# A change to a kernel

A Trainium2 kernel in raw Bass. Each change is traced through the code before it is run; then its result is given, and at the end why.

## The inputs

From the reference program:

~~~python
D_MODEL = 1024
BATCH = 1
SEQ = 1024
DEPTH = 1
HEAD = 64
RMS_EPS = 1e-6
A_WIDTH = D_MODEL
A_HEADS = A_WIDTH // HEAD
DECAY_LORA = 64
ICL_LORA = 64
GATE_LORA = 128
VRES_LORA = 32
A_COLS = 3 * A_WIDTH + DECAY_LORA + ICL_LORA + GATE_LORA
A_SPLITS = (A_WIDTH, 2 * A_WIDTH, 3 * A_WIDTH, 3 * A_WIDTH + DECAY_LORA, 3 * A_WIDTH + DECAY_LORA + ICL_LORA)
GN_EPS = 64e-5
DILATION_GROUPS = ((128, 1), (512, 4), (2048, 16))
B_HEADS_PER_GROUP = 4
B_HEADS = B_HEADS_PER_GROUP * len(DILATION_GROUPS)
B_WIDTH = B_HEADS * HEAD
B_OUT = B_HEADS_PER_GROUP * HEAD
B_COLS = 3 * B_WIDTH
DIL_BLOCK = 128
ROPE_THETA = 10000.0
C_WIDTH = D_MODEL
C_GROUPS = 8
C_CHUNK = 128
C_COLS = 2 * C_WIDTH
LN_EPS = 1e-5
N_BRANCHES = 3
GATE_COLS = N_BRANCHES * D_MODEL
IN_COLS = A_COLS + B_COLS + C_COLS + GATE_COLS
IN_SPLITS = (A_COLS, A_COLS + B_COLS, A_COLS + B_COLS + C_COLS)
N_GROUPS = 4
EXPERTS_PER_GROUP = 8
N_EXPERTS = N_GROUPS * EXPERTS_PER_GROUP
TOP_K = 2
~~~

The reference program's inputs, by name, type and shape:

~~~text
x: float32 [1, 1024, 1024]
norm_mix: float32 [1, 1024]
w_in: float32 [1, 1024, 10752]
mu_a: float32 [1, 3328]
w_decay0: float32 [1, 1024]
w_decay2: float32 [1, 64, 1024]
a0: float32 [1, 1024]
a2: float32 [1, 64, 1024]
g2: float32 [1, 128, 1024]
k_k: float32 [1, 1024]
k_a: float32 [1, 1024]
r_k: float32 [1, 16, 64]
lnx_w: float32 [1, 1024]
lnx_b: float32 [1, 1024]
vres_mu: float32 [0, 32]
vres_w1: float32 [0, 1024, 32]
vres_w2: float32 [0, 32, 1024]
vres_b: float32 [0, 1024]
sgu_ln_w: float32 [1, 1024]
sgu_ln_b: float32 [1, 1024]
sgu_ws: float32 [1, 8, 128, 128]
sgu_bs: float32 [1, 8, 128]
gate_b: float32 [1, 3, 1024]
w_pa: float32 [1, 1024, 1024]
w_pb: float32 [1, 256, 1024]
w_pc: float32 [1, 1024, 1024]
w_out: float32 [1, 1024, 1024]
norm_ffn: float32 [1, 1024]
router_grp: float32 [1, 1024, 4]
router_grp_b: float32 [1, 4]
router_exp: float32 [1, 1024, 32]
router_exp_b: float32 [1, 32]
moe_w1: float32 [1, 32, 1024, 512]
moe_w3: float32 [1, 32, 1024, 512]
moe_w2: float32 [1, 32, 512, 1024]
norm_final: float32 [1024]
~~~

## The kernel

This version passes the check below. Parts that the changes do not touch are left out, as marked.

~~~python
from contextlib import ExitStack
import concourse.bass as bass
from concourse import mybir
import numpy as np
F32 = mybir.dt.float32
I32 = mybir.dt.int32
U32 = mybir.dt.uint32
U8 = mybir.dt.uint8
ALU = mybir.AluOpType
ACT = mybir.ActivationFunctionType
AX = mybir.AxisListType
ds = bass.ds
P = 128
T = 1024
D = 1024
KT = D // P
NT = T // P
HALF = 512
HEAD = 64
A_WIDTH = D
# ... lines 21 to 30 left out
SIDE_STEPS = len(SIDE_WIDE)
LEAD_UNITS = 2
# ... lines 33 to 39 stand in the diff
B_GROUP_HEADS = 4
B_OUT = B_GROUP_HEADS * HEAD
B_WIDTH = 3 * B_OUT
B_COLS = 3 * B_WIDTH
C_WIDTH = D
IN_COLS = A_COLS + B_COLS + 2 * C_WIDTH + 3 * D
# ... lines 46 to 55 left out
FF = D // 2
# ... lines 57 to 59 left out
STATIC_HALVES = 2
STATIC = len(STATIC_EXPERTS)
TOP = STATIC
WHOLE = 13
SMALL = N_EXPERTS - WHOLE
UNITS = WHOLE - STATIC_HALVES // 2 + (SMALL + 1) // 2
TOP_HALF = 2 * UNITS - 1
# ... lines 67 to 73 stand in the diff
GAIN_SLOT = 9
PE_TILES = (0, 2, 4, 6)
def unit_order():
# ... lines 77 to 79 left out
    halves = [((WHOLE + 2 * j, WHOLE + 2 * j + 1), WHOLE - shared + j) for j in range(SMALL // 2)]
    def mixed(span):
        return [unit for two in zip(halves[span], wholes[span]) for unit in two]
    middle = (len(halves) + 1) // 2
    top = [((TOP,), TOP - shared), ((N_EXPERTS - 1, TOP), UNITS - 1)]
    first = [(tuple(range(STATIC_HALVES)), 0)] + [((r,), r - shared) for r in range(STATIC_HALVES, STATIC)]
    return first + mixed(slice(0, middle)) + top + mixed(slice(middle, None))
# ... lines 87 to 91 left out
ROWS = {}
# ... lines 93 to 147 left out
        self.sem, self.names, self.lead, self.seen = sem, names, lead, 0
# ... lines 149 to 154 left out
    def after(self, name, i=0):
        return (i + self.lead) * len(self.names) + self.names.index(name) + 1
# ... lines 157 to 159 left out
    def sb(self, name, shape, dt=F32):
        return self.ctx.enter_context(self.nc.sbuf_tensor(f"{self.tag}_{name}", shape, dt))
    def ps(self, name, shape, dt=F32):
        return self.ctx.enter_context(self.nc.psum_tensor(f"{self.tag}_{name}", shape, dt))
    def sem(self, name):
        if self.cleared_later is not None:
            self.cleared_later.append(self.nc.alloc_semaphore(f"{self.tag}_{name}"))
            return self.cleared_later[-1]
        return self.ctx.enter_context(self.nc.semaphore(f"{self.tag}_{name}"))
# ... lines 169 to 172 left out
def norm_block(nc, k, x, table_rows, ident_d, hT, table, ident, xt, diag, junk, stat, warm, blank, rows, pp, next_loads, next_clears, next_products):
# ... lines 174 to 182 left out
    turned = k.sem("norm_turned")
    prow = pp[:, 4, 0:N_ROWS]
    def bank2(b):
        return pp[:, b:b + 2, :].rearrange("p a n -> p (a n)")
    with nc.Block() as block:
        @block.sync
        def _(sp):
            for t in range(NT):
                sp.dma_start(xt[t], x[t * P:(t + 1) * P, :]).then_inc(x_in[t], 16)
# ... lines 192 to 197 left out
        def _(act):
            act.dma_start(rows, table_rows).then_inc(rows_in, 16)
            act.dma_start(ident[:, :], ident_d).then_inc(ident_in, 16)
            act.wait_ge(warm_in, 1)
            act.activation(warm[:, 1:2], warm[:, 0:1], ACT.Sqrt).then_inc(warm_out, 1)
            def square(t):
# ... lines 204 to 206 left out
                act.activation(junk, xt[t], ACT.Square, accum_out=stat[:, t, 0:1]).then_inc(squares, 1)
# ... lines 208 to 219 left out
        def _(dve):
            def move(t):
                dve.wait_ge(turned, t + 1)
# ... lines 223 to 225 left out
            def scale(t):
                dve.wait_ge(squares, t + 1)
                dve.tensor_scalar(stat[:, t, 1:2], stat[:, t, 0:1], 1.0 / D, RMS_EPS, ALU.mult, ALU.add).then_inc(mean, 1)
                dve.wait_ge(roots, t + 1)
                dve.reciprocal(stat[:, t, 2:3], stat[:, t, 2:3]).then_inc(rstd, 1)
                dve.wait_ge(rstd, t + 1)
                if t >= 2:
                    dve.wait_ge(turned, t - 1)
                if t == 0:
                    dve.wait_ge(ident_in, 16)
                dve.tensor_scalar(diag[t % 2], ident[:, :], stat[:, t, 2:3], None, ALU.mult).then_inc(scaled, 1)
# ... lines 237 to 246 left out
        def _(pe):
# ... lines 248 to 252 left out
            pe.transpose(prow, rows, ident[0:N_ROWS, 0:N_ROWS]).then_inc(table_t, 1)
            for t in range(NT):
# ... lines 255 to 260 left out
                mm.then_inc(turned, 1)
# ... lines 262 to 266 left out
def phase_rwkv(nc, pp, x, table_rows, w_in, w_decay2, a2, g2, cd, hT, table, ident, ya_d, z_channel, z_token, blocks_g, blocks_t, blocks_n, w0, spare_w, w0_in, w1, w1_in, qkv_mm, TS):
    marks = []
    with ExitStack() as ctx:
# ... lines 270 to 315 left out
        cleared = k.sem("cleared")
# ... lines 317 to 342 left out
        PM = sems("pe", "w a v kk rk g var gram turn Z0 X4 T4 N4 X5 N5 UT ER LY S Y")
        PA = sems("act", "k r v sig icl sq P Pinv root yroot yq TT Z0 U LY")
# ... lines 345 to 348 left out
        first = ROWS["w_decay0"][0]
# ... lines 350 to 355 left out
        def bank2(b):
            return pp[:, b:b + 2, :].rearrange("p a n -> p (a n)")
        def units(b):
            return pp[:, b, :].rearrange("p (m n) -> p m n", n=CH)
# ... lines 360 to 399 left out
        def early(p, g):
            return g == 1 and p + 2 < PAIRS
# ... lines 402 to 449 left out
        def first_loads(sp):
# ... lines 451 to 457 left out
            sp.wait_ge(cleared, 1)
# ... lines 459 to 461 left out
        def first_clears(pool):
            pool.memset(lw[:, :, :], 0.0).then_inc(cleared, 1)
# ... lines 464 to 476 left out
        xt = [flat[:, t * D:(t + 1) * D] for t in range(NT - 1)]
# ... lines 478 to 551 left out
        def _(pe):
# ... lines 553 to 738 left out
            def turn(p, j):
                if j == 0:
                    pe.wait_ge(PV["Kh"], p + 1)
                    pe.wait_ge(PV["Bh"], p + 1)
                    pe.wait_ge(PV["vadd"], p + 1)
                    if p:
                        pe.wait_ge(PV["Sf"], STATES * p)
                if p + j == 0:
                    pe.wait_ge(side_dve, summed(LEAD_UNITS - 1, "C22"))
                if j == 1 and p and early(p - 1, 1):
                    pe.wait_ge(side_copied, copied(LEAD_UNITS + 2 * p, "x"))
                elif j == 1 and p:
                    pe.wait_ge(side_dve, summed(LEAD_UNITS + 2 * p - 1, "C22"))
                elif j == 1:
                    pe.wait_ge(side_copied, copied(LEAD_UNITS - 1, "C21"))
                if j >= 2:
                    pe.wait_ge(PA["TT"], 8 * p + j - 1)
                for a, x in enumerate((at, Kh, v, Bh)):
                    mm = pe.transpose(pp[:, turn_bank(j), a * P:(a + 1) * P], x[:, j * P:(j + 1) * P], ident[:, :])
                mm.then_inc(PM["turn"], 1)
# ... lines 759 to 968 left out
        def _(act):
# ... lines 970 to 979 left out
            for h in range(2):
                for j in range(2):
                    act.wait_ge(lora_mm, 2 * h + j + 1)
                    act.activation(half(lo[:, j, :], h), pp[:, LORA_BANK[h][j], :], ACT.Copy, scale=lom[:, j:j + 1]).then_inc(lora_act, 1)
# ... lines 984 to 988 left out
            def shifted_k(p):
# ... lines 990 to 992 left out
                act.activation(scr[:, 1:T], kx[:, 0:T - 1], ACT.Copy, scale=column(MU_K, p)).then_inc(PA["k"], 1)
            def shifted_r(p):
# ... lines 995 to 997 left out
                act.activation(scr[:, 1:T], r_of(p)[:, 0:T - 1], ACT.Copy, scale=column(MU_R, p)).then_inc(PA["r"], 1)
            def shifted_v(p, h):
                act.wait_ge(PV["radd"], 2 * p + 2)
                act.wait_ge(PM["v"], 2 * p + h + 1)
                act.activation(half(v, h), pp[:, V_BANK[h], :], ACT.Copy, scale=rest(MU_V, p)).then_inc(PA["v"], 1)
                n = HALF - h
                act.activation(scr[:, h * HALF + 1:h * HALF + 1 + n], pp[:, V_BANK[h], 0:n], ACT.Copy,
                               scale=column(MU_V, p)).then_inc(PA["v"], 1)
# ... lines 1006 to 1018 left out
            def crossed_square(dst, src, scale, done):
                rows = slice(0, P)
                act.activation(half(dst, 0), half(src, 0), ACT.Square, scale=scale[rows] if scale is not None else 1.0).then_inc(done, 1)
                for r in range(2):
                    rows, other = slice(r * CH, (r + 1) * CH), slice((1 - r) * CH, (2 - r) * CH)
                    act.activation(half(dst[other], 1), half(src[rows], 1), ACT.Square,
                                   scale=scale[rows] if scale is not None else 1.0).then_inc(done, 1)
            def squares(p):
                if p:
                    act.wait_ge(PM["turn"], 8 * p)
                act.wait_ge(PV["kadd"], 2 * p + 2)
                crossed_square(sq, kx, column(K_K, p), PA["sq"])
            def decays(p):
                act.wait_ge(PV["cs"], p + 1)
                act.activation(pinv[:, :], cs[:, :], ACT.Exp, scale=DECAY_SCALE).then_inc(PA["Pinv"], 1)
                act.wait_ge(PA["Pinv"], p + 1)
                act.activation(pw[:, :], cs[:, :], ACT.Exp, scale=-DECAY_SCALE).then_inc(PA["P"], 1)
# ... lines 1036 to 1113 left out
            def turned(p, j):
                act.wait_ge(PM["turn"], 8 * p + j + 1)
# ... lines 1116 to 1123 left out
            def chunks(p, g):
# ... lines 1125 to 1141 left out
                act.activation(LY[:, :, :, :, :].rearrange("p c y j n -> p (c y j n)"), bank2(2), ACT.Copy).then_inc(PA["LY"], 1)
# ... lines 1143 to 1162 left out
            for p in range(PAIRS):
# ... lines 1164 to 1170 left out
                if p + 1 < PAIRS:
# ... lines 1172 to 1184 left out
                    act.wait_ge(PM["turn"], 8 * p + 8)
# ... lines 1186 to 1240 left out
        def _(dve):
# ... lines 1242 to 1309 left out
            def rates(p):
                dve.wait_ge(PA["icl"], 2 * p + 2)
                if p:
                    dve.wait_ge(PM["rk"], p)
                    dve.wait_ge(PM["turn"], 8 * p)
# ... lines 1315 to 1320 left out
            def keys(p):
                mix_shift("k", "kadd", kx, MU_K, p)
                dve.wait_ge(PV["kadd"], 2 * p + 2)
                if p:
                    dve.wait_ge(PM["turn"], 8 * p)
# ... lines 1326 to 1358 left out
                dve.tensor_tensor(kx[:, :], kx[:, :], pinv[:, :], ALU.mult).then_inc(PV["kt"], 1)
# ... lines 1360 to 1424 left out
            def variance(p):
                dve.wait_ge(PM["var"], p + 1)
                dve.tensor_scalar(y_out[:, :], bank2(0 if p + 1 < PAIRS else 5), 1.0 / HEAD, GN_EPS, ALU.mult, ALU.add).then_inc(PV["Yv"], 1)
# ... lines 1428 to 1465 left out
            def chunks(p, g, other):
# ... lines 1467 to 1475 left out
                dve.tensor_tensor(Xf[:, :, :], units(LEVEL_BANK[g]), over(lfold[:, 0, :], GM), ALU.mult).then_inc(PV["Xf"], 1)
# ... lines 1477 to 1481 left out
                for r in range(2):
                    dve.tensor_tensor(TN[:, r, ms, :], TN[:, r, ms, :], units(1 + r), ALU.add).then_inc(PV["TN"], 1)
# ... lines 1484 to 1497 left out
                for c2 in range(2):
                    for upper in range(2):
                        r, xs = 1 - c2, slice(upper * GM // 2, (upper + 1) * GM // 2)
                        dve.tensor_tensor(Xf[rows_of(c2), xs, :], TN[rows_of(r), r, ms, :][:, xs, :],
                                          units(1 + r)[rows_of(r if upper else c2), xs, :], ALU.add).then_inc(PV["N5"], 1)
# ... lines 1503 to 1617 left out
def phase_qkv(nc, pp, w_in, w_pc, w0, w0_in, z_u, z_v, ws, bs, ln_w, ln_b, cd, hT, ident, QK, VS, yC, y_extra, rows, w1, w1_in, mm_done, token_sums):
    with ExitStack() as ctx:
# ... lines 1620 to 1634 left out
        w_s = [k.sem(f"w_s{u}") for u in range(4)]
# ... lines 1636 to 1655 left out
        V = {n: k.sem(f"dve_{n}") for n in ("sin", "cos", "rot", "stats", "mean", "eps", "rstd", "norm", "w", "b", "bias", "out")}
        marks = {}
        block = ctx.enter_context(nc.Block())
        free = VS[:, :, :].rearrange("p t n -> p (t n)")
# ... lines 1660 to 1664 left out
        def bank2(b):
            return pp[:, b:b + 2, :].rearrange("p a n -> p (a n)")
# ... lines 1667 to 1679 left out
        def weights_landed(engine, n):
            if n > 1:
                engine.wait_ge(w_s[n % 4], 16 * (n // 4) + (16 if n % 4 > 1 else 0))
# ... lines 1683 to 1692 left out
            def after(name):
                dve.wait_ge(sums, marks[name])
# ... lines 1695 to 1786 left out
        def _(sp):
            def weights(n):
                sp.dma_start(tiles[n % 4], weight_columns(w_in, COL_B + n * P, P)).then_inc(w_s[n % 4], 16)
# ... lines 1790 to 1955 left out
    for group, first, count, windows, blk in SEGMENTS:
        tiles += [(group, first + i, windows, blk) for i in range(max(count, 1))]
    return tiles
def phase_attend(nc, cd, scratch, z_gate, w_pc, ya_d, QK, VS, ident, table, yA, yB, yC, mT, w_pa, w_pb, wp0, wp0_in, w0_in):
    with ExitStack() as ctx:
# ... lines 1961 to 1978 left out
        pp = k.ps("pp", [P, 8, HALF])
# ... lines 1980 to 1988 left out
        S = k.sem("scores")
        PT = k.sem("turned")
        PV = k.sem("weighted")
        A = {n: k.sem(f"act_{n}") for n in ("q", "e", "PT")}
        V = {n: k.sem(f"dve_{n}") for n in ("mask", "max", "m", "neg", "rden", "O")}
# ... lines 1994 to 2198 left out
            def link(ins):
                step[0] += 1
                ins.then_inc(CV, 1)
                dve.wait_ge(CV, step[0])
# ... lines 2203 to 2229 left out
def phase_merge(nc, z_gates, w_pa, w_pb, yA, yB, table, mT, w_out, wo, wo_in, wp0, wp0_in, spare):
    with ExitStack() as ctx:
# ... lines 2232 to 2240 left out
        pp = k.ps("pp", [P, 8, HALF])
        w_s = [wp0_in] + [k.sem(f"w_s{u}") for u in range(1, 4)]
# ... lines 2243 to 2246 left out
        V = k.sem("dve")
        block = ctx.enter_context(nc.Block())
        gate_b = ROWS["gate_b"][0]
        marks = {}
# ... lines 2251 to 2260 left out
        def _(dve):
# ... lines 2262 to 2266 left out
            def after(name):
                dve.wait_ge(V, marks[name])
            def weight_sums(q):
                a, b = 2 * q, 2 * q + 1
                s1, s2, s3, s4 = Ss[q % 2]
                dve.wait_ge(w_s[a % 4], 32 * (a // 4) + 32)
                dve.wait_ge(w_s[b % 4], 32 * (b // 4) + 32)
# ... lines 2274 to 2299 left out
            dve.wait_ge(w_s[0], 32)
# ... lines 2301 to 2346 left out
        def _(sp):
            def weights(q):
                for kt in (2 * q, 2 * q + 1):
# ... lines 2350 to 2352 left out
                    if kt:
                        sp.dma_start(wp[u][:, 0:KT, :], weight_columns(w_pa, kt * P, P)).then_inc(w_s[u], 16)
                        sp.dma_start(wp[u][:, KT:, :], weight_columns(w_pb, kt * P, P)).then_inc(w_s[u], 16)
# ... lines 2356 to 2371 left out
        def _(pe):
# ... lines 2373 to 2388 left out
            for q in range(Q):
                a, b = 2 * q, 2 * q + 1
                s1, s2, s3, s4 = Ss[q % 2]
                pe.wait_ge(w_s[a % 4], 32 * (a // 4) + 32)
# ... lines 2393 to 2407 left out
                pe.wait_ge(w_s[b % 4], 32 * (b // 4) + 32)
# ... lines 2409 to 2425 left out
def phase_out(nc, x, wr_g, wr_e, rb_g, rb_e, norm_ffn, cd, mT, wo, wo_in, free, ident, x2_d, h2_d, nf,
              slot_u, wts, unit_i, extra_i, tok_u, moe):
    with ExitStack() as ctx:
        k = Kit(nc, "out", ctx)
        NB = UNITS + MAX_EXTRA
# ... lines 2431 to 2437 stand in the diff
        junk = free[:, 6, :]
# ... lines 2439 to 2444 stand in the diff
        ef = k.sb("ef", [P, NT, 2])
        goh = k.sb("goh", [P, NT, N_GROUPS])
        em = k.sb("em", [P, NT, N_EXPERTS])
        O = moe["chosen"]
# ... lines 2449 to 2451 left out
        pp = moe["pp"]
        x_in = [k.sem(f"x_in{u}") for u in range(2)]
        in_s = k.sem("in_s")
        cleared = k.sem("cleared")
        x2_out = [k.sem(f"x2_out{u}") for u in range(2)]
        h2_out = [k.sem(f"h2_out{u}") for u in range(2)]
        proj = k.sem("proj")
        turned = k.sem("turned")
        logits = k.sem("logits")
        spotted = k.sem("spotted")
        first = k.sem("first")
        C = moe["routed"]
        A = k.steps("act", ["squares", "root"], 2)
        V = k.steps("dve", ["x2", "mean", "rstd", "h2", "hb", "logits"], 2)
        block = ctx.enter_context(nc.Block())
        marks, step = moe["marks"], moe["step"]
# ... lines 2468 to 2474 stand in the diff
            return ap.to_broadcast(shape)
        @block.vector
        def _(dve):
            V.start(dve)
            def link(ins, name=None):
                step[0] += 1
                marks[name] = step[0]
                ins.then_inc(C, 1)
                dve.wait_ge(C, step[0])
# ... lines 2484 to 2504 left out
            def residual(t):
# ... lines 2506 to 2508 left out
                dve.tensor_tensor(xt[u], bank2(2 * u), xt[u], ALU.add).then_inc(V.mark("x2"), 1)
                dve.wait_ge(A.sem, A.after("squares", t))
                dve.tensor_scalar(st[u][:, 1:2], st[u][:, 0:1], 1.0 / D, RMS_EPS, ALU.mult, ALU.add).then_inc(V.mark("mean"), 1)
# ... lines 2512 to 2521 stand in the diff
                dve.wait_ge(turned, t + 1)
                if t == 0:
# ... lines 2524 to 2526 left out
                dve.tensor_tensor(hb[u], bank2(4).rearrange("p (k n) -> p k n", k=KT),
# ... lines 2528 to 2531 left out
            def spot(t):
# ... lines 2533 to 2536 left out
                link(dve.tensor_tensor(halves_at[:, t, :, :], wide(cst["slot_back"][:, 0:HALF_SLOTS].unsqueeze(1), shape),
                                       wide(at[:, t, 0:STATIC:2].unsqueeze(2), shape), ALU.is_equal), f"halves{t}")
                link(dve.tensor_scalar(whole_at[:, t, :], cst["slot_back"][:, :], at[:, t, 1:2], None, ALU.is_equal), f"whole{t}")
            for t in range(NT):
                residual(t)
                if t:
                    spot(t - 1)
                logit(t)
# ... lines 2545 to 2551 stand in the diff
            sp.dma_start(xt[1], x[P:2 * P, :]).then_inc(x_in[1], 16)
            sp.wait_ge(cleared, 2)
# ... lines 2554 to 2558 left out
            for name in ROUTE_TABLES:
                sp.dma_start(cst[name][:, :], cd[name]).then_inc(in_s, 16)
            for t in range(NT):
                u = t % 2
                rows = slice(t * P, t * P + P)
# ... lines 2564 to 2570 stand in the diff
                    sp.dma_start(xt[u], x[(t + 2) * P:(t + 3) * P, :]).then_inc(x_in[u], 16)
            for u in range(2):
                sp.wait_ge(x2_out[u], 16 * NT // 2)
                sp.wait_ge(h2_out[u], 16 * NT // 2)
        @block.gpsimd
# ... lines 2576 to 2581 stand in the diff
            def project(t, h, kts):
                for kt in kts:
                    mm = pe.matmul(pp[:, 2 * (t % 2) + h, :], mT[:, kt, t * P:(t + 1) * P],
                                   wo[:, kt, h * HALF:(h + 1) * HALF], start=kt == 0, stop=kt == KT - 1)
                return mm
            def turn(t):
# ... lines 2588 to 2594 stand in the diff
                if t == 0:
                    pe.wait_ge(in_s, 16 * (5 + tables))
# ... lines 2597 to 2600 left out
            def earlier(dst, t):
                if t:
                    pe.wait_ge(C, marks[f"seen{t - 1}"])
                    pe.matmul(dst, cst["ones"][:, :], seen[:, t - 1, :], start=True, stop=False)
            def place(t):
                pe.wait_ge(C, marks[f"chosen{t}"])
# ... lines 2607 to 2615 stand in the diff
                project(t, 0, range(KT))
                if t >= 1:
                    turn(t - 1)
# ... lines 2619 to 2622 left out
                if t >= 2:
                    pe.wait_ge(C, marks[f"whole{t - 2}"])
# ... lines 2625 to 2633 stand in the diff
            pe.matmul(tot_col, seen[:, NT - 2, :], cst["ones"][:, 0:N_EXPERTS], start=True, stop=False)
# ... lines 2635 to 2640 stand in the diff
            A.start(act)
            for t in range(NT):
                u = t % 2
                act.wait_ge(V.sem, V.after("x2", t))
                act.wait_ge(A.sem, A.after("squares", t - 1))
                act.activation(junk, xt[u], ACT.Square, accum_out=st[u][:, 0:1]).then_inc(A.mark("squares"), 1)
                act.wait_ge(V.sem, V.after("mean", t))
                act.activation(st[u][:, 2:3], st[u][:, 1:2], ACT.Sqrt).then_inc(A.mark("root"), 1)
# ... lines 2649 to 2655 stand in the diff
    for n in range(len(RANKS) + 1):
        need = [(w, r, n) for w in ("w1", "w3") for r in RANKS[n]] if n < len(RANKS) else []
# ... lines 2658 to 2662 left out
    return loads, last
def phase_experts(nc, moe, w_d, h2_d, y_d, x2_d, x2, nf, ident, tok_u, unit_i, extra_i, slot_u, wts, norm_final, out, spare):
# ... lines 2665 to 2675 stand in the diff
        E, NB = N_EXPERTS, UNITS + MAX_EXTRA
        base, cap, shift, exc = (k.sb(name, [P, E]) for name in ("base", "cap", "shift", "exc"))
# ... lines 2678 to 2682 left out
        LG, g8, e8, tot_col = moe["LG"], moe["g8"], moe["e8"], moe["tot_col"]
        slot, nb = (k.sb(name, [P, 2, NT]) for name in ("slot", "nb"))
        cum = k.sb("cum", [P, NB + 1])
        cst, O, pos, tot = moe["lists"], moe["chosen"], moe["pos"], moe["tot"]
        table_pp, rank_pp = pp[:, 5, 0:NB + 1], pp[:, 3, 0:E]
        ramp, numbered = (spare[:, u, 0:2 * NT * (NB + 1)].rearrange("p (j t b) -> p j t b", j=2, t=NT) for u in range(2))
        hot = [yo[j][:, :].rearrange("p (t n) -> p t n", t=NT) for j in range(2)]
        C, marks, step = moe["routed"], moe["marks"], moe["step"]
        ids_set, placed, ranked, exps = (k.sem(n) for n in ("ids_set", "placed", "ranked", "exps"))
        xg, x_s, ring, w_s = moe["xg"], moe["x_s"], moe["ring"], moe["w_s"]
        y_s = [k.sem(f"y_s{u}") for u in range(2)]
        x2_in = k.sem("x2_in")
        turned, up1, up3, back, down = (k.sem(n) for n in ("turned", "up1", "up3", "back", "down"))
        xT_s, hid_s, hidT_s = (k.sem(n) for n in ("xT_s", "hid_s", "hidT_s"))
# ... lines 2697 to 2705 left out
        V = k.steps("more_dve", ["xT", "hid"], 2)
# ... lines 2707 to 2717 left out
        def bank2(b):
            return pp[:, b:b + 2, :].rearrange("p a n -> p (a n)")
        def summed_bank(t):
            return 2 * PE_TILES.index(t)
        def each(eng, body, end=None):
            eng.wait_ge(C, marks["listed"])
# ... lines 2724 to 2735 left out
        def weights(w, n, h):
            i = place[w, RANKS[n][h]]
            return ring[i % RING].rearrange("p (k n) -> p k n", k=KT if w != "w2" else FF // P), w_s[i % RING], 16 * (i // RING) + 16
# ... lines 2739 to 2741 left out
                pe.wait_ge(sem, value)
        @block.vector
# ... lines 2744 to 2750 stand in the diff
            def link(ins, name=None):
                step[0] += 1
                marks[name] = step[0]
                ins.then_inc(C, 1)
                dve.wait_ge(C, step[0])
            def wide(ap, shape):
                return ap.to_broadcast(shape)
            def ranks():
# ... lines 2759 to 2764 stand in the diff
                link(dve.tensor_copy(rank[:, :], rank_pp))
                link(dve.scalar_tensor_tensor(out=above[:, :], in0=rank[:, :], scalar=cst["token_ids"][:, 0:1], in1=cst["expert_ids"][:, :],
                                              op0=ALU.is_equal, op1=ALU.mult))
                link(dve.tensor_reduce(uf[:, :], above[:, :], AX.X, ALU.add))
                link(dve.tensor_copy(unit_i[:, :], uf[:, :]), "units")
# ... lines 2770 to 2818 left out
            def tokens():
                dve.wait_ge(placed, 1)
                link(dve.tensor_copy(cum[:, :], table_pp))
                link(dve.tensor_tensor(tok_u[:, 2:], cum[:, 2:NB], cum[:, 3:NB + 1], ALU.subtract), "tokens")
            def overflow_list():
                shape = [P, MAX_EXTRA, N_EXPERTS]
                ids, experts = moe["lists"]["extra_ids"], moe["lists"]["expert_ids"]
# ... lines 2826 to 2828 left out
                link(dve.tensor_tensor(xe, xe, experts[:, :].unsqueeze(1).to_broadcast(shape), ALU.mult))
                link(dve.tensor_reduce(xf[:, 0:MAX_EXTRA], xe, AX.X, ALU.add))
# ... lines 2831 to 2838 stand in the diff
                    dve.wait_ge(back, n)
                    if n >= 2:
                        dve.wait_ge(down, n - 1)
                    dve.tensor_copy(hidT[:, :, :].rearrange("p k s -> p (k s)"), pp[:, 4, :]).then_inc(hidT_s, 1)
                if n < N:
# ... lines 2844 to 2847 left out
                    dve.tensor_tensor(hid[:, :], pp[:, 3, :], act_h[:, :], ALU.mult).then_inc(hid_s, 1)
                    if n + 1 < N:
                        scale(n + 1)
                if n == 0:
# ... lines 2852 to 2854 left out
                    for i, t in enumerate(PE_TILES):
                        for j in range(2):
                            dve.tensor_scalar(diag[i][j], ident[:, :], wts[:, j, t:t + 1], None, ALU.mult).then_inc(spread, 1)
            V.start(dve)
            def body(i):
                dve.wait_ge(M.sem, M.after("turn", i))
                dve.tensor_tensor(xT[0][:, :, :], bank2(0).rearrange("p (k n) -> p k n", k=KT), nf_all, ALU.mult).then_inc(V.mark("xT"), 1)
                dve.wait_ge(M.sem, M.after("w3", i))
                dve.wait_ge(A.sem, A.after("silu", i))
                dve.tensor_tensor(hid[:, :], pp[:, 3, :], act_h[:, :], ALU.mult).then_inc(V.mark("hid"), 1)
# ... lines 2865 to 2874 left out
            def normalise(t):
# ... lines 2876 to 2879 left out
                dve.scalar_tensor_tensor(out=x2[:, t, :], in0=total, scalar=st[:, t, 3:4], in1=gain, op0=ALU.mult, op1=ALU.mult).then_inc(scaled, 1)
# ... lines 2881 to 2891 left out
            add(7)
            for t in (6, 7):
# ... lines 2894 to 2902 stand in the diff
                    continue
                if i >= RING:
                    sp.wait_ge(freed[loads[i - RING][0]], last_unit[loads[i - RING]] + 1)
                e = sp.value_load(unit_i[r:r + 1, 0:1], min_val=0, max_val=N_EXPERTS - 1)
                dst = ring[i % RING].rearrange("p (k n) -> p k n", k=KT if w != "w2" else FF // P)
                sp.dma_start(dst, w_d[w][ds(e, 1), :, :].rearrange("a (p k) n -> p (a k) n", p=P)).then_inc(w_s[i % RING], 16)
            for s in X2_SLOTS:
                last_use(sp, s)
            sp.dma_start(x2[:, :, :], x2_d.rearrange("(t p) n -> p t n", p=P)).then_inc(x2_in, 16)
# ... lines 2912 to 2923 left out
            for t in range(NT):
                sp.wait_ge(scaled, t + 1)
                sp.dma_start(out[t * P:(t + 1) * P, :], x2[:, t, :]).then_inc(stored, 16)
# ... lines 2927 to 2945 stand in the diff
                pool.wait_ge(Q.sem, Q.after("ix", i))
                pool.sem_inc(more_go, 1)
                pool.indirect_dma_start(xg[0][:, :], None, h2_d, bass.IndirectOffsetOnAxis(ap=ix[:, :], axis=0)).then_inc(more_x, 16)
# ... lines 2949 to 2952 left out
            for u in range(2):
                pool.wait_ge(y_s[u], 16 * ((N - u + 1) // 2))
            for t in range(NT):
                for j in range(2):
                    landed = last_in if (t, j) == (NT - 1, 1) else y_in[t]
                    pool.indirect_dma_start(gathered[t][j], None, y_d,
                                            bass.IndirectOffsetOnAxis(ap=slot_u[:, j, t:t + 1], axis=0)).then_inc(landed, 16)
# ... lines 2960 to 2968 stand in the diff
            def up(w, bank, done, n):
                landed(pe, w, n)
                many = len(RANKS[n])
                rows = P // many
                for kt in range(KT):
                    for h in range(many):
                        at = slice(h * rows, h * rows + rows)
                        mm = pe.matmul(pp[at, bank, :], xT[n % 2][:, kt, at], weights(w, n, h)[0][:, kt, :],
# ... lines 2977 to 2985 left out
            def lower(n):
# ... lines 2987 to 2992 left out
                for c in range(2):
                    for j in range(FF // P):
                        for h in range(many):
                            at = slice(h * rows, h * rows + rows)
# ... lines 2997 to 3006 stand in the diff
                    pe.wait_ge(C, marks[f"hot{j}"])
                    for t in range(NT):
                        mm = pe.matmul(table_pp, hot[j][:, t, :], numbered[:, j, t, :], start=j + t == 0, stop=j == 1 and t == NT - 1)
# ... lines 3010 to 3017 stand in the diff
                    if n:
                        pe.wait_ge(silu_s, n)
                    up("w1", 2, up1, n)
# ... lines 3021 to 3026 stand in the diff
                if n == 0:
                    number()
                if n:
                    lower(n - 1)
            pe.wait_ge(xT_s, N)
            pe.wait_ge(hid_s, N)
            pe.wait_ge(hidT_s, N)
            pe.wait_ge(copied, N)
            M.start(pe)
            def body(i):
# ... lines 3037 to 3039 left out
                mm.then_inc(M.mark("turn"), 1)
                pe.wait_ge(more_w, 32 * i + 32)
                pe.wait_ge(V.sem, V.after("xT", i))
# ... lines 3043 to 3049 left out
                pe.wait_ge(V.sem, V.after("hid", i))
# ... lines 3051 to 3074 left out
        def _(act):
            act.wait_ge(C, marks["exponents"])
            act.activation(ex[:, :, :].rearrange("p t g -> p (t g)"), ex[:, :, :].rearrange("p t g -> p (t g)"),
                           ACT.Exp).then_inc(exps, 1)
            for n in range(N + 1):
                if n < N:
# ... lines 3081 to 3083 left out
                    act.activation(act_h[:, :], pp[:, 2, :], ACT.Silu).then_inc(silu_s, 1)
                if n:
# ... lines 3086 to 3089 left out
                    act.activation(yo[u][:, :], bank2(6), ACT.Copy).then_inc(copied, 1)
                    act.wait_ge(copied, m + 1)
                    act.dma_start(y_d[BLOCK_OF[m] * SLOTS:(BLOCK_OF[m] + 1) * SLOTS, :], yo[u][:, :]).then_inc(y_s[u], 16)
            A.start(act)
            act.sem_inc(more_y, 16)
            def body(i):
                act.wait_ge(hid_s, N)
                act.wait_ge(y_s[0], 16 * ((N + 1) // 2))
                act.wait_ge(M.sem, M.after("w1", i))
                act.wait_ge(V.sem, V.after("hid", i - 1))
                act.activation(act_h[:, :], pp[:, 2, :], ACT.Silu).then_inc(A.mark("silu"), 1)
                act.wait_ge(M.sem, M.after("w2", i))
                act.wait_ge(more_y, 16 * i + 16)
                act.activation(yo[0][:, :], bank2(6), ACT.Copy).then_inc(A.mark("y"), 1)
                act.wait_ge(A.sem, A.after("y", i))
                act.dma_start(y_d[ds((i + UNITS) * SLOTS, SLOTS), :], yo[0][:, :]).then_inc(more_y, 16)
            each(act, body)
            for t in range(NT):
# ... lines 3108 to 3116 left out
                act.activation(st[:, t, 2:3], st[:, t, 0:1], ACT.Sqrt, bias=st[:, t, 1:2], scale=1.0 / D).then_inc(roots, 1)
def program(nc, d, c, out):
    with ExitStack() as ctx:
        k = Kit(nc, "main", ctx)
        ident = k.sb("ident", [P, P])
# ... lines 3122 to 3125 left out
        tok_u = k.sb("tok_u", [P, UNITS + MAX_EXTRA], U32)
        unit_i = k.sb("unit_i", [P, 1], I32)
        nf = k.sb("nf", [P, KT])
        with ExitStack() as mixers:
# ... lines 3130 to 3136 left out
            pp = Kit(nc, "first", banks).ps("pp", [P, 8, HALF])
# ... lines 3138 to 3140 left out
            with ExitStack() as attention:
                ka = Kit(nc, "att", attention)
                QK = ka.sb("QK", [P, 2 * B_WIDTH // P, T])
                VS = ka.sb("VS", [P, 24, B_OUT])
# ... lines 3145 to 3149 left out
            with ExitStack() as weights:
                kw = Kit(nc, "moe", weights)
                own_ring = kw.sb("ring", [P, RING - 6, KT * FF])
                ring = [own_ring[:, s, :] for s in range(RING - 6)]
                ring += [yC[:, 4 * s:4 * s + 4, :].rearrange("p k n -> p (k n)") for s in range(2)]
                ring += [mT[:, 4 * s:4 * s + 4, :].rearrange("p k n -> p (k n)") for s in range(2)]
                ring += [yAB[:, 4 * s:4 * s + 4, :].rearrange("p k n -> p (k n)") for s in range(2)]
                wo = yC[:, :, :]
                wo_in = kw.sem("wo_in")
                phase_merge(nc, d["z_channel"], d["w_pa"], d["w_pb"], yA, yB, table, mT, d["w_out"], wo, wo_in, wp0, wp0_in, own_ring[:, 0:4, :])
                w_d = {"w1": d["moe_w1"], "w3": d["moe_w3"], "w2": d["moe_w2"]}
                moe = {"ring": ring, "extra_i": extra_i, "w_s": [kw.sem(f"w_s{s}") for s in range(RING)],
                       "x_s": [kw.sem(f"x_s{u}") for u in range(2)], "xg": [w1[:, :, :].rearrange("p k n -> p (k n)"), kw.sb("xg1", [P, D])[:, :]]}
# ... lines 3163 to 3168 stand in the diff
                moe["pos"] = moe["pp"][:, 7, 0:NT * N_EXPERTS].rearrange("p (t e) -> p t e", t=NT)
                moe["tot_col"] = moe["pp"][0:N_EXPERTS, 2, 0:N_EXPERTS]
                moe["tot"] = moe["pp"][:, 4, HALF - N_EXPERTS:HALF]
                def fetch(engine, i):
                    w, rank = expert_loads()[0][i]
                    assert rank < STATIC
                    dst = ring[i].rearrange("p (k n) -> p k n", k=KT if w != "w2" else FF // P)
                    engine.dma_start(dst, w_d[w][STATIC_EXPERTS[rank]].rearrange("(p k) n -> p k n", p=P)).then_inc(moe["w_s"][i], 16)
                moe["fetch"] = fetch
                phase_out(nc, d["x"], d["router_grp"], d["router_exp"], d["router_grp_b"], d["router_exp_b"], d["norm_ffn"], c,
                          mT, wo, wo_in, yAB, ident, d["x2"], d["h2"], nf, slot_u, wts, unit_i, extra_i, tok_u, moe)
                phase_experts(nc, moe, w_d, d["h2"], d["y"], d["x2"], mT, nf, ident, tok_u, unit_i, extra_i, slot_u, wts, d["norm_final"], out,
# ... lines 3181 to 3209 left out
~~~

## The check

Each version is built for the chip and then run in the instruction-level simulator with its race detector on. The run must end, and the outputs must be finite and agree with the reference within bounds. A version can fail by a data race, a semaphore race, a deadlock, NaN or inf, wrong values, a read of memory that it has not written, or a refusal by the build. The simulator fills memory that was never written with NaN and refuses most reads of bytes that still belong to an earlier tile.

## Change 1, to the kernel above

~~~diff
--- before.py
+++ after.py
@@ -33,7 +33,6 @@
 LAST_WINDOW = LEAD_UNITS + 2 * (PAIRS - 1)
 WIDE_UNITS = (*range(LEAD_UNITS), LAST_WINDOW, SIDE_UNITS - 1)
 FRONT_SPINS = 4
-ROUTE_SPINS = 5
 FAR = 4 * T
 LORA_BANK = ((4, 7), (0, 1))
 A_COLS = 3 * A_WIDTH + 256
@@ -67,7 +66,6 @@
 MAX_EXTRA = 24
 EXTRA_RUN = 4
 RING = 10
-EARLY_LOADS = 7
 STATIC_LOADS = 8
 X2_SLOTS = (6, 7)
 Y_SLOTS = (3, 4, 5, 8)
@@ -2431,7 +2429,7 @@
         wr = k.sb("wr", [P, KT, 40])
         rb = k.sb("rb", [P, 40])
         xt = [free[:, u, :] for u in range(2)]
-        h2 = [free[:, 2 + u, :] for u in range(2)]
+        h2 = [free[:, 2 + u, :] for u in range(2)] + [moe["rows"][:, u, :] for u in range(NT - 2)]
         hb = [free[:, 4 + u, :].rearrange("p (k n) -> p k n", k=KT) for u in range(2)]
         halves_at = free[:, 8, :].rearrange("p (t h n) -> p t h n", t=NT, h=2)
         whole_at = free[:, 9, :].rearrange("p (t n) -> p t n", t=NT)
@@ -2439,6 +2437,7 @@
         st = [k.sb(f"st{u}", [P, 4]) for u in range(2)]
         cst = {name: moe["lists"][name] if name in moe["lists"] else k.sb(name, [P, n]) for name, n in ROUTE_TABLES.items()}
         LG, g8, e8 = moe["LG"], moe["g8"], moe["e8"]
+        nought = k.sb("nought", [P, P])
         gi = k.sb("gi", [P, NT, 8], U32)
         ei = k.sb("ei", [P, NT, 8], U32)
         gf = k.sb("gf", [P, NT])
@@ -2468,7 +2467,7 @@
         tables = len(ROUTE_TABLES)
         pos, tot = moe["pos"], moe["tot"]
         tot_col = moe["tot_col"]
-        first_pp = [pp[:, b, 0:1] for b in range(2)]
+        first_pp = pp[:, 3, 0:1]
         def bank2(b):
             return pp[:, b:b + 2, :].rearrange("p a n -> p (a n)")
         def wide(ap, shape):
@@ -2512,10 +2511,7 @@
                 dve.wait_ge(A.sem, A.after("root", t))
                 dve.reciprocal(st[u][:, 3:4], st[u][:, 2:3]).then_inc(V.mark("rstd"), 1)
                 dve.wait_ge(V.sem, V.after("rstd", t))
-                if t >= 2:
-                    dve.wait_ge(h2_out[u], 16 * (t // 2))
-                    dve.wait_ge(turned, t - 1)
-                dve.tensor_scalar(h2[u].rearrange("t (k p) -> t k p", k=KT), xt[u].rearrange("t (p k) -> t k p", k=KT),
+                dve.tensor_scalar(h2[t].rearrange("t (k p) -> t k p", k=KT), xt[u].rearrange("t (p k) -> t k p", k=KT),
                                   st[u][:, 3:4], None, ALU.mult).then_inc(V.mark("h2"), 1)
             def logit(t):
                 u = t % 2
@@ -2545,7 +2541,7 @@
                 choose(t)
             spot(NT - 1)
             dve.wait_ge(first, 1)
-            link(dve.tensor_copy(tok_u[:, 0:2], pp[:, 0:2, 0:1].rearrange("p b o -> p (b o)")), "first")
+            link(dve.tensor_copy(tok_u[:, 1:2], first_pp), "first")
         @block.sync
         def _(sp):
             sp.dma_start(xt[0], x[0:P, :]).then_inc(x_in[0], 16)
@@ -2564,7 +2560,7 @@
                 sp.wait_ge(V.sem, V.after("x2", t))
                 sp.dma_start(x2_d[rows, :], xt[u]).then_inc(x2_out[u], 16)
                 sp.wait_ge(V.sem, V.after("h2", t))
-                sp.dma_start(h2_d[rows, :], h2[u]).then_inc(h2_out[u], 16)
+                sp.dma_start(h2_d[rows, :], h2[t]).then_inc(h2_out[u], 16)
                 if t + 2 < NT:
                     sp.wait_ge(x2_out[u], 16 * (t // 2) + 16)
                     sp.wait_ge(A.sem, A.after("squares", t))
@@ -2576,6 +2572,7 @@
         def _(pool):
             pool.memset(wr[:, :, :], 0.0).then_inc(cleared, 1)
             pool.memset(rb[:, :], NEG).then_inc(cleared, 1)
+            pool.memset(nought[:, :], 0.0).then_inc(cleared, 1)
         @block.tensor
         def _(pe):
             pe.wait_ge(wo_in, 16)
@@ -2588,7 +2585,7 @@
                 pe.wait_ge(V.sem, V.after("h2", t))
                 pe.wait_ge(V.sem, V.after("hb", t - 1))
                 for kt in range(KT):
-                    mm = pe.transpose(bank2(4)[:, kt * P:(kt + 1) * P], h2[t % 2][:, kt * P:(kt + 1) * P], ident[:, :])
+                    mm = pe.transpose(bank2(4)[:, kt * P:(kt + 1) * P], h2[t][:, kt * P:(kt + 1) * P], ident[:, :])
                 mm.then_inc(turned, 1)
             def logit(t):
                 u = t % 2
@@ -2607,9 +2604,16 @@
                 pe.matmul(pos[:, t, :], cst["before"][:, :], O[:, 2, t, :], start=t == 0, stop=True).then_inc(spotted, 1)
             def early(ts):
                 for t in ts:
-                    for b, name, hot in ((0, "halves", halves_at[:, t, :, :].rearrange("p h n -> p (h n)")), (1, "whole", whole_at[:, t, :])):
-                        pe.wait_ge(C, marks[f"{name}{t}"])
-                        mm = pe.matmul(first_pp[b], hot, cst["token_ids"][:, t:t + 1], start=t == 0, stop=t == NT - 1)
+                    pe.wait_ge(C, marks[f"whole{t}"])
+                    mm = pe.matmul(first_pp, whole_at[:, t, :], cst["token_ids"][:, t:t + 1], start=t == 0, stop=t == NT - 1)
+                return mm
+            def select(ts):
+                for t in ts:
+                    pe.wait_ge(V.sem, V.after("h2", t))
+                    pe.wait_ge(C, marks[f"halves{t}"])
+                    for kt in range(KT):
+                        mm = pe.matmul(bank2(0)[:, kt * P:(kt + 1) * P], h2[t][:, kt * P:(kt + 1) * P],
+                                       halves_at[:, t, :, :].rearrange("p h n -> p (h n)"), start=False, stop=t == NT - 1 and kt % 4 == 3)
                 return mm
             for t in range(NT):
                 pe.wait_ge(V.sem, V.after("x2", t - 2))
@@ -2625,9 +2629,15 @@
                 if t >= 1:
                     earlier(pos[:, t - 1, :], t - 1)
                     place(t - 1)
-            early(range(NT - 2))
+            pe.wait_ge(V.sem, V.after("x2", NT - 2))
+            pe.wait_ge(cleared, 3)
+            pe.wait_ge(C, marks["halves3"])
+            for b in range(2):
+                pe.matmul(pp[:, b, :], nought[:, :], halves_at[:, 0:4, :, :].rearrange("p t h n -> p (t h n)"), start=True, stop=False)
+            select(range(4))
             turn(NT - 1)
-            early(range(NT - 2, NT - 1))
+            select(range(4, NT - 1))
+            early(range(NT - 1))
             earlier(pos[:, NT - 1, :], NT - 1)
             logit(NT - 1)
             earlier(tot, NT - 1)
@@ -2635,6 +2645,7 @@
             place(NT - 1)
             pe.matmul(tot_col, O[:, 2, NT - 1, :], cst["ones"][:, 0:N_EXPERTS], start=False, stop=True)
             pe.matmul(tot, cst["ones"][:, :], O[:, 2, NT - 1, :], start=False, stop=True)
+            select(range(NT - 1, NT)).then_inc(moe["selected"], 1)
             early(range(NT - 1, NT)).then_inc(first, 1)
         @block.scalar
         def _(act):
@@ -2649,7 +2660,7 @@
                 if t < 4:
                     moe["fetch"](act, t)
             act.wait_ge(proj, NT)
-            for i in range(4, EARLY_LOADS):
+            for i in range(4, STATIC_LOADS):
                 moe["fetch"](act, i)
 def expert_loads():
     loads, last = [], {}
@@ -2665,11 +2676,11 @@
     with ExitStack() as ctx:
         k = Kit(nc, "own", ctx)
         N = len(RANKS)
-        xT = [k.sb(f"xT{u}", [P, KT, P]) for u in range(2)]
-        act_h = k.sb("act_h", [P, FF])
-        hid = k.sb("hid", [P, FF])
-        hidT = k.sb("hidT", [P, FF // P, P])
-        yo = [k.sb(f"yo{u}", [P, D]) for u in range(2)]
+        rows = moe["rows"]
+        xT = [rows[:, u, :].rearrange("p (k n) -> p k n", k=KT) for u in range(2)]
+        act_h, hid = (rows[:, 2, u * FF:(u + 1) * FF] for u in range(2))
+        hidT = rows[:, 3, 0:FF].rearrange("p (k n) -> p k n", n=P)
+        yo = [rows[:, 4 + u, :] for u in range(2)]
         ix = k.sb("ix", [P, 1], U32)
         st = k.sb("st", [P, NT, 4])
         pp = moe["pp"]
@@ -2744,7 +2755,10 @@
         def _(dve):
             nf_all = nf[:, :].unsqueeze(2).to_broadcast([P, KT, P])
             def scale(n):
-                dve.wait_ge(turned, n + 1)
+                if n:
+                    dve.wait_ge(turned, n)
+                else:
+                    dve.wait_ge(moe["selected"], 1)
                 if n >= 2:
                     dve.wait_ge(up3, n - 1)
                 dve.tensor_tensor(xT[n % 2][:, :, :], bank2(0).rearrange("p (k n) -> p k n", k=KT), nf_all, ALU.mult).then_inc(xT_s, 1)
@@ -2759,6 +2773,7 @@
                 link(dve.scalar_tensor_tensor(out=key[:, :], in0=tot, scalar=float(E), in1=cst["rank_key"][:, :], op0=ALU.mult, op1=ALU.add))
                 link(dve.tensor_scalar(key_col[0:E, :], tot_col[:, 0:1], float(E), cst["rank_col"][0:E, :], ALU.mult, ALU.add))
                 link(dve.tensor_scalar(above[0:E, :], key[0:E, :], key_col[0:E, :], None, ALU.is_lt), "above")
+            def units():
                 link(dve.tensor_tensor(ex[:, :, 0:4], LG[:, :, 0:4], wide(g8[:, :, 0:1], [P, NT, 4]), ALU.subtract))
                 link(dve.tensor_tensor(ex[:, :, 4:5], e8[:, :, 1:2], e8[:, :, 0:1], ALU.subtract), "exponents")
                 dve.wait_ge(ranked, 1)
@@ -2831,8 +2846,9 @@
                 link(dve.tensor_copy(xf[:, MAX_EXTRA:], over[:, 1, N_EXPERTS - 1:]))
                 link(dve.tensor_copy(moe["extra_i"][:, :], xf[:, :]), "listed")
             ranks()
+            scale(0)
+            units()
             room()
-            scale(0)
             slots()
             for n in range(N + 1):
                 if n:
@@ -2894,9 +2910,6 @@
                 normalise(t)
         @block.sync
         def _(sp):
-            sp.wait_ge(x_s[0], 16)
-            for i in range(EARLY_LOADS, STATIC_LOADS):
-                moe["fetch"](sp, i)
             sp.wait_ge(C, marks["units"])
             for i, (w, r) in enumerate(loads):
                 if i < STATIC_LOADS:
@@ -2927,19 +2940,19 @@
             sp.wait_ge(stored, 16 * NT)
         @block.gpsimd
         def _(pool):
-            for n in range(2):
-                pool.indirect_dma_start(xg[n][:, :], None, h2_d, bass.IndirectOffsetOnAxis(ap=tok_u[:, n:n + 1], axis=0)).then_inc(x_s[n], 16)
+            pool.indirect_dma_start(xg[1][:, :], None, h2_d, bass.IndirectOffsetOnAxis(ap=tok_u[:, 1:2], axis=0)).then_inc(x_s[1], 16)
             pool.wait_ge(C, marks["ramp"])
             for j in range(2):
                 pool.tensor_tensor(numbered[:, j, :, :], ramp[:, j, :, :], cst["token_ids"][:, :].unsqueeze(2).to_broadcast([P, NT, NB + 1]),
                                    ALU.mult).then_inc(ids_set, 1)
             pool.wait_ge(C, marks["tokens"])
             for n in range(2, N):
-                pool.wait_ge(turned, n - 1)
+                if n >= 3:
+                    pool.wait_ge(turned, n - 2)
                 pool.indirect_dma_start(xg[n % 2][:, :], None, h2_d,
                                         bass.IndirectOffsetOnAxis(ap=tok_u[:, BLOCK_OF[n]:BLOCK_OF[n] + 1], axis=0)).then_inc(x_s[n % 2], 16)
             Q.start(pool)
-            pool.wait_ge(turned, N)
+            pool.wait_ge(turned, N - 1)
             def body(i):
                 pool.wait_ge(M.sem, M.after("turn", i - 1))
                 pool.tensor_copy(ix[:, :], tok_u[:, ds(i + UNITS, 1)]).then_inc(Q.mark("ix"), 1)
@@ -2960,9 +2973,8 @@
         @block.tensor
         def _(pe):
             def turn(n):
-                pe.wait_ge(x_s[n % 2], 16 * (n // 2) + 16)
-                if n:
-                    pe.wait_ge(xT_s, n)
+                pe.wait_ge(x_s[n % 2], 16 * ((n + 1) // 2))
+                pe.wait_ge(xT_s, n)
                 for kt in range(KT):
                     mm = pe.transpose(bank2(0)[:, kt * P:(kt + 1) * P], xg[n % 2][:, kt * P:(kt + 1) * P], ident[:, :])
                 mm.then_inc(turned, 1)
@@ -2997,10 +3009,6 @@
                             mm = pe.matmul(pp[at, 6 + c, :], hidT[:, j, at], weights("w2", n, h)[0][:, j, c * HALF:(c + 1) * HALF],
                                            start=j == 0, stop=j == FF // P - 1)
                 mm.then_inc(down, 1)
-            def spin(n):
-                pe.wait_ge(w_s[0], 16)
-                for _ in range(n):
-                    pe.matmul(pp[:, 6, :], ident[:, :], ring[0][:, 0:HALF], start=True, stop=True)
             def number():
                 for j in range(2):
                     pe.wait_ge(ids_set, j + 1)
@@ -3010,8 +3018,6 @@
                 mm.then_inc(placed, 1)
             pe.wait_ge(C, marks["above"])
             pe.matmul(rank_pp, moe["ones"][0:E, :], above[0:E, :], start=True, stop=True).then_inc(ranked, 1)
-            spin(ROUTE_SPINS)
-            turn(0)
             for n in range(N + 1):
                 if n < N:
                     pe.wait_ge(xT_s, n + 1)
@@ -3021,6 +3027,8 @@
                 if n:
                     turn_back(n - 1)
                 if n < N:
+                    if n == 0:
+                        pe.wait_ge(C, marks["units"])
                     up("w3", 3, up3, n)
                     if n + 1 < N:
                         turn(n + 1)
@@ -3163,6 +3171,7 @@
                 moe["lists"] = {name: kw.sb(name, [P, ROUTE_TABLES[name]])
                                 for name in ("extra_ids", "expert_ids", "thresholds", "block_start", "slot_back", "token_ids", "ones", "rank_key", "rank_col")}
                 moe["ones"] = moe["lists"]["ones"]
+                moe["rows"], moe["selected"] = kw.sb("rows", [P, NT - 2, D]), kw.sem("selected")
                 moe["LG"], moe["g8"], moe["e8"] = (kw.sb(name, [P, NT, n]) for name, n in (("LG", 40), ("g8", 8), ("e8", 8)))
                 moe["chosen"] = kw.sb("chosen", [P, 3, NT, N_EXPERTS])
                 moe["pp"], moe["routed"], moe["marks"], moe["step"] = kw.ps("pp", [P, 8, HALF]), kw.sem("routed"), {}, [0]
~~~

### Trace

1. Hunks in order.
- ROUTE_SPINS and EARLY_LOADS are deleted.
- `h2` grows from two buffers to eight: `free[:,2..3]` plus `moe["rows"][:,0..5]`.
- `nought` [128,128] is added and cleared by the pool (third `cleared` increment).
- `first_pp` moves from banks 0 and 1 to bank 3, column 0. DVE fills only `tok_u[:,1:2]`.
- DVE drops its `h2_out` and `turned` waits.
- PE gains `select` into banks 0 and 1, a zeroing matmul per bank, and `selected`.
- ACT fetches loads 4 to 7; SP's late fetch of load 7 goes, with its `x_s[0]` wait.
- In phase_experts `xT`, `act_h`, `hid`, `hidT` and `yo` become views of `rows`.
- `scale(0)` waits for `selected`; `units()` is split out of `ranks()`; `turn(0)` and `spin` go; `x_s` and `turned` counts shift by one.
- PE waits for "units" before the first `up("w3")`.

2. Can DVE overwrite an `h2` still being read? `h2[t]` is distinct for t = 0..7: t=0,1 in `free` rows 2 and 3, t=2..7 in `rows` 0..5. No buffer is written twice in phase_out, so the `h2_out` wait has no object. The dropped `turned >= t-1` is also implied: DVE's `logit(t-2)` already did `dve.wait_ge(turned, t + 1)` with value t-1. `free` rows 0,1 (xt), 4,5 (hb), 6 (junk), 8 and 9 do not overlap rows 2 and 3. SP's `h2_out[u]` now may have several DMAs in flight, but its only remaining wait is the full `16 * NT // 2` = 64, with four DMAs of 16 each. Full counts mean landed.

3. `cleared`: SP waits for 2 and three increments now exist. Can the third memset stand in for one of the first two? Each Q7 core runs strictly in order, and an instruction completes only when all eight cores are done, as the Trainium skill's GPSIMD reference states. Completion of memset 3 therefore implies 1 and 2. PE waits for 3 before reading `nought`.

4. The zeroing matmuls. Output `pp[:, b, :]` is 512 columns, one bank. The moving operand `halves_at[:, 0:4]` has 4·2·64 = 512 contiguous columns (1024 elements of `free[:,8,:]` over 8·2). It is finite 0/1 data, ready by `marks["halves3"]`; `link` waits on each step, so halves 0..2 precede it. Zero times finite gives zeros. Banks 0 and 1 were last written by `project(6, ·)` (2·(6%2)=0) and read by DVE's x2 of t=6; `V.after("x2", NT - 2)` orders that. t=7 uses banks 2 and 3.

5. Does `start=False` accumulate correctly? The Trainium skill's PSUM page says `first_mm` clears the bank's bits and sets those it writes; all 512 columns are thus set, and eight groups of 128 columns add onto zero. No later printed matmul in phase_out starts in banks 0 or 1: `turn(7)` uses 4 and 5, `pos` 7, `tot_col` 2, `tot` 4, `first_pp` 3. The logits bank is in left-out lines; the earlier code kept `first_pp` in banks 0 and 1 open across `logit(7)`, so a start there would have broken it. `stop` falls on kt=3 and kt=7 only, the last matmul of each bank; `last_mm` has no hardware effect.

6. Value: out[feature, slot] = sum over tokens of h2[token, feature]·halves[token, slot]. That is the transpose of the gathered rows, in the layout `turn(0)` gave, slot order (h n) matching the former stationary operand. Empty slots now hold zeros instead of token 0's row, finite either way.

7. Is there a cycle at the tail? PE after the loop has done `place(6)`. DVE at t=7 runs residual(7), spot(6), logit(7). `select(range(4))` needs h2 0..3 and halves3: ready. `turn(7)` needs h2(7), which depends on project(7), already issued. `select(4..6)` and `early(0..6)` need spot(6), which precedes DVE's wait on `turned` 8, and `turn(7)` is issued first. `place(7)` precedes `select(7)`, which needs halves7. DVE's final `first` wait is met by `early(7)`. No cycle.

8. Bank 3: `early(0)` starts there after `turn(7)` has waited for h2(7), later than x2(7) reading banks 2 and 3. Nothing printed starts bank 3 again before `early(7)`. The DVE copy follows `first`. `tok_u` column 0 is now unwritten; printed readers take column 1, `BLOCK_OF[n]` from n=2, and `i + UNITS`. `unit_order` gives block 0 to the first unit and 1 to (2,), others from 2 up, so column 0 has no printed reader.

9. Load 7 goes into `ring[7]` = `mT[:,4:8]`, read by `project` for kt 4..7. ACT waits for `proj` NT first, the wait already covering loads 4 and 5, which overwrite all of `wo` in yC, kt=7 included. So the last projection matmul is complete. `loads` skip i < 8 in SP, so load 7 is issued once.

10. `rows` reuse: can DVE's `scale(0)` overwrite h2[2] while the h2 DMA or PE reads it? SP waits for `h2_out` before its block function ends, and the pool's first gather reads `tok_u` and `h2_d` with no wait of its own, so the passing code already relies on the block boundary. `selected` independently orders PE's select reads; `turn(7)` is earlier in PE order. Views have matching shapes: xT [128,8,128], act_h/hid 512, hidT 4·128, yo 1024. `up` has a local `rows`, which does not touch the outer one.

11. Counts. `turn(1)` waits x_s[1] at 16, n=2 waits x_s[0] at 16 (its first gather), n=3 waits x_s[1] at 32, n=4 x_s[0] at 32: all exact. `turned` is n after turn(n); `scale(n)` waits n. Pool n=3 waits turned 1 (turn(1) read xg[1]); n=2 has no earlier printed reader of xg[0] in this phase; after the loop N-1 is the total. `xT_s >= n` before `turn(n)` covers DVE reading banks 0 and 1; turn(1) comes after scale(0).

12. Start of experts: PE's rank matmul writes bank 3 after "above"; the `first` copy is before the boundary. DVE goes scale(0), then `units()` waiting `ranked`. PE needs xT_s 1, then `up("w1")` into bank 2, where `tot_col` was read before "above". The wait on `units` lets `rank_pp` be copied before `up("w3", 3, ...)` overwrites bank 3. DVE's `units` needs only the rank matmul, so nothing is circular. `marks["units"]` exists when PE is traced, as DVE is defined first. Dropping `spin` loses only `w_s[0] >= 16`; `up` has its own `landed`.

13. Space: `rows` is 24 KiB against 22 KiB removed from phase_experts, so +2 KiB there. phase_out holds 24.5 KiB more than before, and its total cannot be formed from printed lines. This remains open, though phase_out's printed tiles are small.

14. No printed line shows a fault. The riskiest new access is the accumulation into banks 0 and 1 read by `scale(0)`, closed by `V.after("x2", NT - 2)`, the zeroing start and `dve.wait_ge(moe["selected"], 1)`. The residual risk is space in phase_out and unseen waits on `turned`. The forecast is a pass.

Verdict before the run: it passes the check (chance of passing: 83 in 100).

### Result

The version passed the check.

## Why change 1 passed

A near version failed with a data race:

~~~text
PsumBankConflict: PSUM bank conflict (core 0): PE WRITE(moe_pp) and the earlier DVE READ(moe_pp) both use PSUM bank 3, partitions 0-31, and nothing orders them: the earlier instruction is DVE instruction #1895 and engine PE is only synchronized with DVE instructions through #1892.
Prior Instruction I-15850 : DVE TensorCopy wait:S[own_ranked]>=1 out=[dt.float32@own_rank_set:[[32, 128], [1, 32]]] in=[dt.float32@moe_pp_set+1536:[[4096, 128], [1, 32]]]  update:S[moe_routed]++1
[cut]
~~~

From that version to this one:

~~~diff
--- before.py
+++ after.py
@@ -3028,4 +3028,6 @@
                     turn_back(n - 1)
                 if n < N:
+                    if n == 0:
+                        pe.wait_ge(C, marks["units"])
                     up("w3", 3, up3, n)
                     if n + 1 < N:
~~~

The change moves `scale(0)` ahead of `units()`, and this is where the order could most easily have broken. `units()` holds `link(dve.tensor_copy(rank[:, :], rank_pp))`, and `rank_pp` is `pp[:, 3, 0:E]`, in bank 3. PE writes that bank in `up("w3", 3, up3, n)`.

Before the change `scale(0)` came after the whole of `ranks()`, so `pe.wait_ge(xT_s, n + 1)` also implied that the copy was done. After the move it does not. The added `pe.wait_ge(C, marks["units"])` restores the order, because the copy is a `link` step that precedes the one marked "units".

The near version lacks only that wait. Its message names the DVE TensorCopy that waits on `own_ranked` and reads `moe_pp` at 1536 = 3·512, 32 columns, in conflict with a PE write to bank 3. PE was synchronized through #1892 and the copy is #1895. The two subtractions of `units()` fit between, so #1892 is likely `scale(0)`. The PE instruction is not named; `up("w3")` is likely.

The message supplies the conflict. The Trainium skill's PSUM page gives the rule: different engines must not access one bank and quadrant at once.

The wait adds no cycle: between `scale(0)`, which PE has already waited for through `xT_s`, and "units", DVE waits for another engine only on `ranked`, which PE raises earlier.

On a chip. No chip run of this version is shown, and a pass in the simulator leaves that open.

The trace in hindsight. Step 12 decided it: the wait "lets `rank_pp` be copied before `up("w3", 3, ...)` overwrites bank 3". It did not say that `xT_s` used to give this order, and step 14 named the accumulation in banks 0 and 1 as the riskiest access instead.

Step 1 says "`x_s` and `turned` counts shift by one"; for `x_s[1]` they do not: 16 and 32 at n = 1 and 3, old and new alike. Step 11 has the right numbers.

Step 13 recounts: `rows` 24 KiB, removed 8+2+2+2+8 = 22 KiB. The pass settles its space doubt for the build.

Step 5 inferred the unprinted logits bank, and step 8 assumed the unprinted `shared`; the simulator run raised neither.

To carry over. When an instruction that raises a semaphore is moved ahead of others on its engine, list every wait on that semaphore in other engines and check which later accesses, PSUM bank reads included, it used to cover.
